# A change to a kernel

A Trainium2 kernel in raw Bass. Each change is traced through the code before it is run; then its result is given, and at the end why.

## The inputs

From the reference program:

~~~python
D_MODEL = 2048
BATCH = 1
SEQ = 256
DEPTH = 1
MLA_HEADS = 8
QK_NOPE = 128
QK_ROPE = 64
V_HEAD = 128
Q_LORA = 512
KV_LORA = 512
ROPE_THETA = 10000.0
SWA_Q_HEADS = 16
SWA_KV_HEADS = 2
SWA_GROUP = SWA_Q_HEADS // SWA_KV_HEADS
SWA_HEAD_DIM = 64
WINDOW = 128
BLOCK = 128
REL_BUCKETS = 32
REL_MAX_DIST = 128
MLP_HIDDEN = 4 * D_MODEL
EPS = 1e-6
MLA_WIDTH = MLA_HEADS * V_HEAD
SWA_WIDTH = SWA_Q_HEADS * SWA_HEAD_DIM
MIX_WIDTH = MLA_WIDTH + SWA_WIDTH
SWA_KV_WIDTH = SWA_KV_HEADS * SWA_HEAD_DIM
IN_WIDTH = Q_LORA + KV_LORA + QK_ROPE + SWA_WIDTH + 2 * SWA_KV_WIDTH
IN_SPLIT_POINTS = (
    Q_LORA,
    Q_LORA + KV_LORA,
    Q_LORA + KV_LORA + QK_ROPE,
    Q_LORA + KV_LORA + QK_ROPE + SWA_WIDTH,
    Q_LORA + KV_LORA + QK_ROPE + SWA_WIDTH + SWA_KV_WIDTH,
)
SGU_WIDTH = D_MODEL // 2
SGU_CHUNK = 128
SGU_GROUPS = 8
SGU_GROUP_DIM = SGU_WIDTH // SGU_GROUPS
HY_WIDTH = D_MODEL // 2
HY_ORDER = 2
HY_SHORT = 3
HY_EMB = 33
HY_BANDS = (HY_EMB - 1) // 2
def setup_inputs(seed=0):
    out = dict(first_inputs(seed))
    for name, value in second_inputs(seed + 1).items():
        if name != "x":
            out[name + "_2"] = value
    return out
def setup_inputs(seed=0):
    import zlib
    import numpy as np
    out = dict(_drawn_inputs(seed))
    spreads = {}
    factors = {'attn_norm': 3.325,
     'q_a_norm': 8.0,
     'kv_a_norm': 6.016,
     'sinks': 8.0,
     'b_ada_2': 8.0,
     'b_in_2': 8.0,
     'sgu_ln_g_2': 192.368,
     'sgu_ln_b_2': 200.0,
     'sgu_b_2': 200.0,
     'hy_conv_w_2': 2.876,
     'hy_conv_b_2': 8.0,
     'hy_w1_2': 7.767,
     'hy_b1_2': 8.0,
     'hy_w2_2': 6.526,
     'hy_b2_2': 8.0,
     'hy_freq_2': 8.0,
     'hy_w3_2': 5.813,
     'hy_skip_2': 2.994,
     'w_branch_b_2': 2.927,
     'b_o_2': 200.0,
     'ln1_b_2': 2.831,
     'b_m1_2': 8.0,
     'b_m2_2': 8.0,
     'ln2_b_2': 2.749,
     'sgu_w_2': 3.071}
    for name, (base, spread) in spreads.items():
        noise = np.random.default_rng([zlib.crc32(name.encode()), seed]).standard_normal(out[name].shape)
        drawn = base * np.exp(spread * noise) if base else spread * noise
        out[name] = __import__('jax').numpy.asarray(drawn.astype(out[name].dtype))
    for name, factor in factors.items():
        out[name] = (out[name] * factor).astype(out[name].dtype)
    return out
~~~

## The kernel

This version passes the check below. Parts that the changes do not touch are left out, as marked.

~~~python
import math
from contextlib import ExitStack
import concourse.bass as bass
import numpy as np
from concourse import mybir
F32 = mybir.dt.float32
F32R = mybir.dt.float32r
I32 = mybir.dt.int32
BF16 = mybir.dt.bfloat16
ALU = mybir.AluOpType
ACT = mybir.ActivationFunctionType
AX = mybir.AxisListType
P = 128
D = 2048
S = 256
NB = S // P
DC = D // P
Q_LORA = 512
KV_LORA = 512
# ... lines 20 to 23 left out
SWH = 16
SWD = 64
NPAIR = SWH // 2
# ... lines 27 to 31 left out
ALPHA = 2.0 ** 0.25
# ... lines 33 to 35 left out
TILE = 2048
RING = 5
HIGH = 3
T_IN, T_KR, T_QB, T_KVB, T_WOUT = 0, 18, 19, 22, 26
T_MLP1 = 42
T_Z = 170
T_BA, T_BB, T_WO, T_MLP2 = 242, 250, 258, 274
SWA_0, MLA_0 = 9, T_WOUT
LAST = (T_Z - 1, T_MLP2 - 1, 401)
FIRST = (T_Z, T_MLP2)
# ... lines 46 to 57 left out
U_IN, U_QB, U_KVB, U_WOUT, U_MLP1, U_Z = 0, 10, 16, 22, 30, 78
U_BA, U_BB, U_WO, U_MLP2, U_END = 114, 122, 130, 134, 182
# ... lines 60 to 66 stand in the diff
COND_STEPS = (*COND_STEPS, *(T_MLP2 + QT + UPT + 2 * i for i in range(N_ADA - len(COND_STEPS))))
EARLY = len(COND_MLP1) + len(COND_Z)
assert len(COND_STEPS) == N_ADA and EARLY + len(COND_LATE) == 80
WOUT_ORDER = [(n, k) for n in range(4) for k in range(2)] + [(0, 2), (1, 2), (0, 3), (1, 3), (2, 2), (2, 3), (3, 2), (3, 3)]
def stream_order():
    order, a = [("w", w) for w in range(T_MLP1 + 2)], 0
# ... lines 73 to 79 left out
ORDER = stream_order()
WHERE = {what: n for n, what in enumerate(ORDER)}
# ... lines 82 to 91 stand in the diff
    if w == T_KR:
        return "narrow", U_IN + 9, 0
    if w < T_QB:
        return "cross", U_IN + w // 2, 8 * (w % 2)
    if w < T_KVB:
        return "pair", U_QB + 2 * (w - T_QB), 0
    if w < T_KVB + 2:
        return "tok", U_KVB + w - T_KVB, 0
    if w < T_WOUT:
        return "pair", U_KVB + 2 * (w - T_KVB) - 2, 0
    if w < T_MLP1:
        n, kq = WOUT_ORDER[w - T_WOUT]
        return "tok", U_WOUT + n + (4 if kq >= 2 else 0), 4 * kq
    if T_Z <= w < T_BA:
        l = (0, 2, 1, 3)[w - T_Z] if w < T_Z + 4 else w - T_Z
        return "cross", U_Z + l // 2, 8 * (l % 2)
    if T_BA <= w < T_BB:
        return "whole", U_BA + w - T_BA, 0
    if T_BB <= w < T_WO:
        return "half", U_BA + w - T_BA, 0
    if T_WO <= w < T_MLP2:
        return "tok", U_WO + (w - T_WO) // 4, 4 * ((w - T_WO) % 4)
    t0, u0 = (T_MLP1, U_MLP1) if w < T_Z else (T_MLP2, U_MLP2)
    q, l = divmod(w - t0, QT)
    if w < t0 + 4:
        l = (0, 2, 1, 3)[l]
    if l < UPT:
        return "up", u0 + QU * q + l // 2, 8 * (l % 2)
    return "tok", u0 + QU * q + UPU + (l - UPT) // 4, 4 * (l % 4)
def begins(w):
    kind, u, k0 = job(w)
    return kind in ("whole", "half", "pair", "narrow") or k0 == 0 or T_WOUT <= w < T_MLP1 and k0 == 8
def ends(w):
    kind, u, k0 = job(w)
# ... lines 126 to 128 left out
        return k0 in (4, 12)
# ... lines 130 to 160 left out
def _program(nc, dram, out, ctx):
    names = {}
    def sem(name):
        if name not in names:
            names[name] = ctx.enter_context(nc.semaphore(name))
        return names[name]
    A0 = -(-nc.sbuf_base // 64) * 64
    ctx.enter_context(nc.sbuf_tensor("arena", [P, 53200], F32))
    def at(name, shape, dt, off):
        return nc.alloc_sbuf_tensor_at(name, shape, dt, offset=A0 + off)
    K = 1024
# ... lines 172 to 178 stand in the diff
    H = 112 * K
    hs = at("hs", [P, DC, 2 * S], F32R, H)
# ... lines 181 to 249 left out
    g1_row = at("g1_row", [P, D], F32, Z + 16 * K)
    g2_row = at("g2_row", [P, D], F32, Z + 16 * K)
    f_sum = at("f_sum", [P, NB, D], F32, Z + 24 * K)
    fn_row = at("fn_row", [P, D], F32, Z + 32 * K)
    bo_row = at("bo_row", [P, D], F32, Z + 24 * K)
# ... lines 255 to 272 left out
    mixs = at("mixs", [P, DC, 2 * S], F32R, H)
# ... lines 274 to 307 left out
    def f(ap):
        return ap.bitcast(F32)
    loaded = [sem(f"weights_loaded_{i}") for i in range(RING)]
    hi_ready, lo_ready = sem("hi_ready"), sem("lo_ready")
    tile_done = sem("tile_done")
    cross_ready, squared, act_hi = sem("cross_ready"), sem("squared"), sem("act_hi")
    psum_free = [sem(f"psum_free_{i}") for i in range(2)]
# ... lines 315 to 321 stand in the diff
    def summed(e, u, w):
        if T_QB <= w < T_KVB and u % 2 == 0:
            e.wait_ge(sem("half_done"), w - T_QB + 1)
        elif T_KVB + 2 <= w < T_WOUT and u % 2 == 0:
            e.wait_ge(sem("half_done"), w - T_QB - 1)
# ... lines 327 to 333 stand in the diff
        bank = turned_bank(4 + 2 * (n % 2))
        return bank if t is None else bank[:, :, t * P:t * P + P]
    def part_turned(p):
        return turned_part[:, p] if p < 4 else turned[:, p - 4]
    def part_xs(p, half):
        n, t = PARTS[p]
        a = half * S + (0 if t is None else t * P)
        return xs[:, 4 * n:4 * n + 4, a:a + (S if t is None else P)]
# ... lines 342 to 347 left out
    def block(n):
        return slice(512 * n, 512 * n + 512)
    blk = ctx.enter_context(nc.Block())
    @blk.sync
    def _(sp):
# ... lines 353 to 364 left out
        for t in range(NB):
            sp.dma_start(resid[:, t, :], dram["x"][:, t, :]).then_inc(sem("tokens_loaded"), 16)
        load(4)
        for n in range(RING, len(ORDER)):
            kind, k = ORDER[n - RING]
            if kind == "w":
                sp.wait_ge(tile_done, k + 1)
# ... lines 372 to 380 left out
    def _(pool):
# ... lines 382 to 415 left out
        pool.wait_ge(tile_done, T_Z)
        pool.dma_start(sgw[:], dram["sgw"]).then_inc(sem("sgu_loaded"), 16)
        pool.dma_start(sgb[:], dram["sgb"]).then_inc(sem("sgu_loaded"), 16)
        pool.wait_ge(sem("seam_turned"), since("f", "turned") + 6)
        pool.dma_start(parked, resid[:]).then_inc(sem("resid_moved"), 16)
# ... lines 421 to 434 left out
        pool.dma_start(resid[:], parked).then_inc(sem("resid_moved"), 16)
        pool.wait_ge(sem("resid_moved"), 32)
        pool.wait_ge(sem("conv_out"), 4)
        pool.dma_start(bo_row[:], dram["bo_row"]).then_inc(sem("rows_loaded"), 16)
        pool.wait_ge(sem("rows_loaded"), 16)
        pool.dma_start(fn_row[:], dram["fn_row"]).then_inc(sem("rows_loaded"), 16)
# ... lines 441 to 445 left out
        pool.dma_start(g1_row[:], gates[0:1].rearrange("a c p -> a (c p)").broadcast_to([P, D])).then_inc(
            sem("gate_loaded"), 16)
        pool.wait_ge(sem("gate_loaded"), 16)
        pool.wait_ge(evac_done, U_WO)
        pool.dma_start(bm_row[:], dram["bm_row"]).then_inc(sem("bm_loaded"), 16)
# ... lines 451 to 457 stand in the diff
        pool.wait_ge(sem("gate_stored"), 32)
        pool.dma_start(g2_row[:], gates[1:2].rearrange("a c p -> a (c p)").broadcast_to([P, D])).then_inc(
            sem("gate_loaded"), 16)
    @blk.tensor
    def _(pe):
        def weights_moved(w, rhs, k0, nj, u, off, first, last, ready):
            for j in range(nj):
# ... lines 465 to 467 left out
                for c in range(2):
                    a = off + (j * 2 + c) * P
                    o2 = acc(u)[:, c]
                    hi, lo = high(w)[:, a:a + P], w_lo[:, place(w) % RING, a:a + P]
# ... lines 472 to 475 left out
        def narrow(w, rhs, u):
            for k in range(DC):
                o2 = acc(u)[0:ROPE, 0]
                a = slice(k * ROPE, k * ROPE + ROPE)
                hi, lo = high(w)[:, a], w_lo[:, place(w) % RING, a]
# ... lines 481 to 484 left out
        def both_halves(w, rhs, k0, nj, u, first, last, ready, hook):
            for j in range(nj):
# ... lines 487 to 493 left out
                hi = [high(w)[:, (j * 2 + c) * P:(j * 2 + c) * P + P] for c in range(2)]
                lo = [w_lo[:, place(w) % RING, (j * 2 + c) * P:(j * 2 + c) * P + P] for c in range(2)]
# ... lines 496 to 498 left out
                for c in range(2):
                    mm = pe.matmul(out[c], hi[c], rhs[:, k, :], start=(first and j == 0), stop=end)
                if not end:
                    for c in range(2):
                        mm = pe.matmul(out[c][:, S:2 * S], lo[c], rhs[:, k, 0:S], start=False, stop=False)
            return mm
# ... lines 505 to 516 stand in the diff
                        o2 = ps[:, 2 * (u % 2) + t, :]
                        x_hi, x_lo = rhs[:, k, t * P:t * P + P], rhs[:, k, S + t * P:S + t * P + P]
                        pe.matmul(o2, x_hi, hi, start=False, stop=False)
                        pe.matmul(o2, x_lo, hi, start=False, stop=False)
                        mm = pe.matmul(o2, x_hi, lo, start=False, stop=(v == w and j == 3))
                    if t == 1:
                        mm.then_inc(tile_done, 1)
                if t == 0:
                    mm.then_inc(sem("half_done"), 1)
        def first_tiles(name, w):
            lo = since(name, "lo")
            pair = (w, w + 1)
            def high_part(v, k, t):
                u = job(v)[1]
                x = xs[:, k, :].rearrange("p (h t s) -> p h t s", h=2, t=2)[:, :, t, :]
                for c in range(2):
# ... lines 533 to 555 stand in the diff
                    for c in range(2):
                        a = (k * 2 + c) * P
                        mm = pe.matmul(ps[:, 2 * (u % 2) + c, S:2 * S], w_lo[:, place(v) % RING, a:a + P], xs[:, k, 0:S],
                                       start=False, stop=False)
                mm.then_inc(tile_done, 1)
        def turn_part(name, p):
            n, t = PARTS[p]
            if p in (0, 2):
                pe.wait_ge(sem("seam_normed"), since(name, "normed") + p // 2 + 1)
            else:
                pe.wait_ge(sem("seam_scaled"), since(name, "scaled") + {1: 1, 3: 2, 4: 3, 5: 4}[p])
            turn_block(n, 4 + 2 * (n % 2), range(NB) if t is None else (t,)).then_inc(sem("seam_turned"), 1)
        def tokens_moved(w, rhs, k0, u, first, last):
            for j in range(4):
                k = k0 + j
                a = j * 512
                hi, lo = high(w)[:, a:a + 512], w_lo[:, place(w) % RING, a:a + 512]
# ... lines 573 to 579 left out
        def tile(w, rhs, ready=None, hook=None):
            kind, u, k0 = job(w)
            first = begins(w)
            pe.wait_ge(lo_ready, w + 1)
            if first and u >= 2:
                pe.wait_ge(psum_free[u % 2], u // 2)
            if kind == "pair":
                weights_moved(w, rhs, 0, 4, u, 0, True, True, ready).then_inc(sem("half_done"), 1)
                if hook is not None:
                    hook()
                if u + 1 >= 2:
                    pe.wait_ge(psum_free[(u + 1) % 2], (u + 1) // 2)
                mm = weights_moved(w, rhs, 0, 4, u + 1, 1024, True, True, ready)
            elif kind == "tok":
                if ready is not None:
                    pe.wait_ge(*ready(k0 // 4))
                mm = tokens_moved(w, rhs, k0, u, first, ends(w))
            elif kind == "narrow":
                mm = narrow(w, rhs, u)
            elif kind in ("up", "cross", "whole"):
                mm = both_halves(w, rhs, k0, 8, u, first, ends(w), ready, hook)
            else:
                if hook is not None:
                    weights_moved(w, rhs, k0, 4, u, 0, first, False, ready)
                    hook()
                    mm = weights_moved(w, rhs, k0 + 4, 4, u, 1024, False, ends(w), ready)
                else:
                    mm = weights_moved(w, rhs, k0, 8, u, 0, first, ends(w), ready)
            mm.then_inc(tile_done, 1)
        def stats(src, n, first, last, bank=4):
# ... lines 610 to 813 left out
                    mm.then_inc(sem("spectrum_made"), 1)
# ... lines 815 to 824 stand in the diff
                    tile(w, xs, rhs_ready if w < t0 + 4 else None)
                    if after is not None and w == t0:
                        after()
                elif l < UPT + 4:
                    tile(w, hs, lambda g: (evac_done, u0 + QU * q + 2 * (g + 1)))
                else:
                    tile(w, hs)
                if t0 == T_MLP1:
                    filter_work(w - T_MLP1)
                if w == T_MLP2 + 2 * QT + 20:
                    pe.wait_ge(sem("gate_column"), 1)
                    turn_gate(80).then_inc(sem("gate_turned"), 1)
        def turn_out(n, t):
            if n < 2:
                pe.wait_ge(sem("seam_normed"), since("ln2", "normed") + 2 * t + n + 1)
            else:
                pe.wait_ge(sem("seam_scaled"), since("ln2", "scaled") + 2 * t + n - 1)
            if n == 3 and t == 0:
                pe.wait_ge(psum_free[(U_END - 1) % 2], (U_END - 1) // 2 + 1)
            mm = turn_block(n, (4, 6, 0, 2)[n], (t,))
            if t == 1:
                mm.then_inc(sem("seam_turned"), 1)
        mlp(T_MLP1, U_MLP1, lambda h: (sem("m_lo"), h // 2 + 1), after=lambda: m_turn(3))
# ... lines 848 to 871 left out
        def back(i):
            pe.wait_ge(sem("y_made"), i + 1)
            for c in range(4):
                for j in range(2):
                    for m in range(2):
# ... lines 877 to 886 stand in the diff
                stats(sq[:, 1], 1, True, True, bank=4 + j).then_inc(sem("v_summed"), 1)
# ... lines 888 to 919 left out
                turn_gate(32).then_inc(sem("gate_turned"), 1)
# ... lines 921 to 932 stand in the diff
    @blk.scalar
    def _(act):
# ... lines 935 to 943 stand in the diff
            m = columns_of(w)
            act.activation(high(w)[:, 0:m], stage[:, n % RING, 0:m], ACT.Copy).then_inc(hi_ready, 1)
# ... lines 946 to 952 left out
        def square_last(t):
            act.wait_ge(*((evac_done, U_Z) if t else (sem("first_half_added"), 1)))
            act.wait_ge(sem("block_squared"), 7 + t)
            act.activation(junk[:, t], resid[:, t, block(3)], ACT.Square, accum_out=sums[:, t, 3:4]).then_inc(
# ... lines 957 to 962 left out
        def token_root(a=slice(0, NB)):
            roots[1] += 1
            act.wait_ge(sem("token_var_ready"), roots[1])
            act.activation(root_[:, a], var[:, a], ACT.Sqrt).then_inc(sem("token_root_ready"), 1)
# ... lines 967 to 973 stand in the diff
                ins = act.activation(part_turned(p)[:, i], part_bank(p)[:, i], ACT.Identity,
                                     bias=mod[:, sh + k:sh + k + 1], scale=mod[:, sc + k:sc + k + 1])
# ... lines 976 to 983 stand in the diff
            if name == "f":
                return act.activation(a, a, ACT.Copy, scale=r_tok[:, t:t + 1])
            return act.activation(a, a, ACT.Identity, bias=rt[:, t:t + 1], scale=r_tok[:, t:t + 1])
        def into_stage(name, sh, sc, w):
            if name == "f":
                square_last(0)
            token_root(slice(0, 1))
# ... lines 991 to 1000 stand in the diff
            scale_part(name, 2, 1).then_inc(sem("seam_scaled"), 1)
            upper(name, 2, sh, sc)
            part_hi(name, 2)
            upper(name, 3, sh, sc)
            part_hi(name, 3)
            split(w + 2)
# ... lines 1007 to 1016 left out
        for g in range(4):
            act.wait_ge(sem(f"x_loaded_{g}"), 16)
            for i in range(4 * g, 4 * g + 4):
                act.activation(xin[:, i, 0:S], xraw[:, i, S:2 * S], ACT.Copy, scale=col("attn_norm", i)).then_inc(
# ... lines 1021 to 1031 left out
        def take_turned(b):
# ... lines 1033 to 1035 left out
            act.activation(prob_t[:, 0:4], ps[:, 6, :].rearrange("p (a b) -> p a b", b=P), ACT.Copy).then_inc(
                sem("probs_t_ready"), 1)
            act.activation(prob_t[:, 4:6], ps[:, 7, 0:2 * P].rearrange("p (a b) -> p a b", b=P), ACT.Copy).then_inc(
                sem("probs_t_ready"), 1)
        def take_cross(u, w, dst):
            b = 2 * (u % 2)
            act.wait_ge(tile_done, w + 1)
# ... lines 1043 to 1053 stand in the diff
        def swa_out(b):
            act.wait_ge(sem("values_ready"), b + 1)
            act.activation(q_swa[:, b, :], ps[:, 6, 0:S], ACT.Copy).then_inc(sem("attn_out"), 1)
        for w in range(T_IN, T_QB):
# ... lines 1058 to 1060 left out
            if w != 1:
                split(w + 2)
            if 0 < b < NPAIR:
                softmax_exp(b)
                act.activation(st[:, 22:26], st[:, 18:22], ACT.Exp).then_inc(sem("sink_exp"), 1)
# ... lines 1066 to 1071 stand in the diff
            if 1 <= b <= NPAIR:
                swa_out(b - 1)
            if w == 0:
                split(3)
                act.wait_ge(sem("tokens_loaded"), 16 * NB)
                for t in range(NB):
                    act.activation(aside[:, t], resid[:, t, :], ACT.Square, accum_out=sums[:, t, 0:1]).then_inc(
# ... lines 1079 to 1081 left out
            if w == SWA_0 - 1:
                softmax_exp(0)
                act.activation(st[:, 22:26], st[:, 18:22], ACT.Exp).then_inc(sem("sink_exp"), 1)
# ... lines 1085 to 1094 stand in the diff
                take_cross(job(w)[1], w, in_cross)
        def c_row_out(i):
            act.wait_ge(sem("c_rows"), i + 1)
            act.activation((r_q, r_kv)[i][:], ps[:, 4 + i, 0:S], ACT.Copy).then_inc(sem("c_taken"), 1)
        for w in range(T_QB, T_WOUT):
# ... lines 1100 to 1105 left out
            if w == T_QB + 2:
                act.wait_ge(tile_done, T_QB)
                act.wait_ge(sem("attn_out"), NPAIR)
                act.activation(xin[:, 0:NH, 0:S], q_swa[:], ACT.Copy).then_inc(sem("swa_hi"), 1)
            if w == T_QB + 1:
                act.wait_ge(sem("rope_spread"), 1)
                act.activation(k_rope[:], ps[:, 7, :].rearrange("p (c s) -> p c s", c=2), ACT.Copy).then_inc(
# ... lines 1113 to 1122 left out
        def head_take_turned(h):
            act.wait_ge(sem("head_turned"), h + 1)
            i = 3 * (h % 2)
            act.activation(prob_t[:, i:i + 3], ps[:, 6, 0:3 * P].rearrange("p (a b) -> p a b", b=P),
                           ACT.Copy).then_inc(sem("head_probs_t"), 1)
        def head_hi(h):
            act.wait_ge(sem("head_valued"), h + 1)
            act.activation(xin[:, NH + h, 0:S], ps[:, 7, 0:S], ACT.Copy).then_inc(sem("head_hi"), 1)
# ... lines 1131 to 1153 left out
        def take_up(u, w):
            i = up_count(u)
            b = 2 * (u % 2)
            act.wait_ge(tile_done, w + 1)
# ... lines 1158 to 1160 left out
            act.activation(tev[:, u % 2], ps[:, b:b + 2, S:2 * S], ACT.Copy).then_inc(cross_ready, 1)
            j = i % UPU
# ... lines 1163 to 1169 stand in the diff
            a = w - T_MLP1
            if a == 18:
                act.wait_ge(sem("hid_arg"), 1)
                act.activation(hid[0:64, :], hid_a[0:64, :], ACT.Sin).then_inc(sem("hid_sin"), 1)
            if a == 21:
# ... lines 1175 to 1177 left out
                act.activation(hid_k[:], hid[:], ACT.Copy).then_inc(sem("hid_hi"), 1)
            for i in range(4):
                if w == filter_tile(i) - 4:
                    act.wait_ge(sem("w3_loaded"), 64 * (i + 1))
                    act.activation(w3_hi[:], w3[:], ACT.Copy).then_inc(sem("w3_high"), 1)
# ... lines 1183 to 1187 left out
            for i in range(4):
                if w == filter_tile(i) + 6:
# ... lines 1190 to 1192 left out
                    act.activation(k_made[:, 1:4:2], ps[:, 5:8:2, :], ACT.Copy).then_inc(sem("odd_taken"), 1)
# ... lines 1194 to 1239 left out
        for w in range(T_Z, T_BA):
# ... lines 1241 to 1259 left out
            if ends(w):
# ... lines 1261 to 1268 left out
                else:
                    act.activation(tev[:, u % 2], ps[:, b:b + 2, S:2 * S], ACT.Copy).then_inc(cross_ready, 1)
# ... lines 1271 to 1278 left out
            if w in (T_Z + 19, T_Z + 21):
                j = (w - T_Z - 19) // 2
                act.wait_ge(sem("vn_turned"), j + 1)
                act.activation(vn_tok[:, j].rearrange("p (a b) -> p a b", a=2), ps[:, 6:8, :], ACT.Copy).then_inc(
                    sem("vn_taken"), 1)
            if w == T_Z + 29:
                act.wait_ge(sem("gated"), 1)
                act.activation(y_a[:, :, 0:S], z_v[:], ACT.Copy).then_inc(sem("ya_hi"), 1)
        def take_yb(half):
            act.wait_ge(sem("conv_out"), 3 + half)
            act.wait_ge(tile_done, T_BA)
            act.activation(y_b[:, 4 * half:4 * half + 4, 0:S], z_h[:, 4 * half:4 * half + 4, :],
                           ACT.Copy).then_inc(sem("yb_hi"), 1)
        def take_gate(i):
# ... lines 1293 to 1295 left out
            act.activation(gate_t[:], ps[0:DC, 6, 0:P], ACT.Copy).then_inc(sem("gate_taken"), 1)
# ... lines 1297 to 1305 left out
        def mix_hi(u):
            act.wait_ge(sem("mix_ready"), u - U_BB + 1)
            c = 2 * (u - U_BB)
            act.activation(mixs[:, c:c + 2, 0:S], tev[:, u % 2], ACT.Copy).then_inc(sem("mix_hi"), 1)
        for w in range(T_BB, T_WO):
            split(w + 2)
# ... lines 1312 to 1318 stand in the diff
        for w in range(T_MLP2, N_TILES):
            if T_MLP2 < w < N_TILES - 2:
                split(w + 2)
            kind, u, _ = job(w)
# ... lines 1323 to 1326 left out
        for t in range(NB):
            token_root(slice(t, t + 1))
            for n in (2, 3):
                scale_part("ln2", n, t).then_inc(sem("seam_scaled"), 1)
        for n in range(4):
            act.wait_ge(sem("seam_turned"), since("ln2", "turned") + n + 1)
# ... lines 1333 to 1343 left out
    def _(dve):
        done = [0]
        def link(ins):
            ins.then_inc(sem("vec_step"), 1)
            done[0] += 1
            dve.wait_ge(sem("vec_step"), done[0])
        tt, ts, stt = dve.tensor_tensor, dve.tensor_scalar, dve.scalar_tensor_tensor
        def split(w):
            slot = place(w) % RING
            dve.wait_ge(hi_ready, w + 1)
            m = columns_of(w)
            tt(w_lo[:, slot, 0:m], stage[:, slot, 0:m], f(high(w)[:, 0:m]), ALU.subtract).then_inc(lo_ready, 1)
        def rsqrt(bank, n, eps, dst, k):
            link(ts(va[:], ps[:, bank, 0:S], 1.0 / n, eps, ALU.mult, ALU.add))
            dve.nop().then_inc(sem("var_ready"), 1)
# ... lines 1359 to 1416 left out
        def softmax_norm(b, swa):
            prob = prob_of(b)
            dve.wait_ge(sem("exp_done"), 4 * (b + 1))
            if swa:
                dve.wait_ge(sem("sink_exp"), b + 1)
                link(tt(st[:, 14:18], st[:, 14:18], st[:, 22:26], ALU.add))
            link(dve.reciprocal(st[:, 26:30], st[:, 14:18]))
            r = st[:, 26:30].rearrange("p (h j) -> p h j", h=2)
            tt(prob[:, :, 0:P], prob[:, :, 0:P], r[:, :, 0:1].broadcast_to([P, 2, P]), ALU.mult)
            tt(prob[:, :, P:3 * P], prob[:, :, P:3 * P], r[:, :, 1:2].broadcast_to([P, 2, 2 * P]),
               ALU.mult).then_inc(sem("probs_ready"), 1)
        def latent(i):
            for c in range(LC):
                dve.wait_ge(sem("c_hi"), LC * i + c + 1)
                dst = (c_q, c_kv)[i]
                ins = stt(dst[:, c, S:2 * S], c_raw[:, 4 * i + c, :], col(("q_a_norm", "kv_a_norm")[i], c),
                          f(dst[:, c, 0:S]), ALU.mult, ALU.subtract)
            ins.then_inc(sem("latent_split"), 1)
        def fold_latent(i):
            dve.wait_ge(sem("c_squared"), i + 1)
            link(tt(sqf[:, 0:2], sqf[:, 0:2], sqf[:, 2:4], ALU.add))
            tt(sqf[:, 0], sqf[:, 0], sqf[:, 1], ALU.add).then_inc(sem("c_folded"), 1)
# ... lines 1439 to 1443 left out
        def positions():
# ... lines 1445 to 1451 left out
            tt(rel_part[:, 2], rel[:, 0], rel_part[:, 1], ALU.subtract).then_inc(sem("rel_split"), 1)
        def chunk_steps(ch):
# ... lines 1454 to 1460 left out
            stt(steps[:, ch % 2], pq, col("thr"), pk, ALU.subtract, ALU.is_ge).then_inc(sem("steps_ready"), 1)
# ... lines 1462 to 1477 left out
        for w in range(T_IN, T_QB):
            b = w - SWA_0
            if 0 < b < NPAIR:
                softmax_max(b, SWA_SCALE, bias[:, 2 * b:2 * b + 2, :], True)
# ... lines 1482 to 1488 stand in the diff
            if w == 2:
# ... lines 1490 to 1493 left out
            if w == 3:
                dve.wait_ge(sem("rx_spread"), 1)
                link(dve.tensor_copy(r_x[:], ps[:, 7, 0:S]))
                dve.nop().then_inc(sem("rx_taken"), 1)
                dve.wait_ge(cross_ready, 1)
                t = in_cross[:, 0]
                took(tt(t, acc(U_IN), t, ALU.add), U_IN)
# ... lines 1501 to 1506 stand in the diff
                summed(dve, u, w)
# ... lines 1508 to 1512 left out
            if w == SWA_0 - 2:
# ... lines 1514 to 1528 stand in the diff
        def head_max(h):
# ... lines 1530 to 1533 left out
            stt(prob, ps[:, 4 + h % 2, 0:3 * P], MLA_SCALE, mask[:], ALU.mult, ALU.add).then_inc(
# ... lines 1535 to 1600 left out
        for w in range(T_WOUT, T_MLP1):
# ... lines 1602 to 1611 left out
            if i == 14:
# ... lines 1613 to 1615 left out
                dve.nop().then_inc(sem("cond_made"), 1)
# ... lines 1617 to 1623 left out
        def condition(w):
            n = place(w) + 1
            kind, a = ORDER[n] if n < len(ORDER) else ("w", 0)
            if kind == "a":
                dve.wait_ge(loaded[n % RING], 16 * (n // RING + 1))
                src = stage[:, n % RING, :]
                stt(src, src, 1.0, cond[:], ALU.mult, ALU.mult, accum_out=mod[:, a:a + 1]).then_inc(ada_mac, 1)
        def take_up(u, second):
# ... lines 1632 to 1636 left out
            if second:
                k = 2 * i - 2 * 4 * UPU
                stt(t[:, 0], main[:, 0], col("b_m1", k), t[:, 0], ALU.add, ALU.add)
                took(stt(t[:, 1], main[:, 1], col("b_m1", k + 1), t[:, 1], ALU.add, ALU.add), u)
            else:
                took(tt(t, main, t, ALU.add), u)
            stt(t, t, 0.0, t, ALU.max, ALU.mult).then_inc(squared, 1)
            dve.wait_ge(act_hi, i + 1)
# ... lines 1645 to 1652 stand in the diff
                dve.wait_ge(sem("block_squared"), 4)
# ... lines 1654 to 1656 left out
            a = w - T_MLP1
# ... lines 1658 to 1663 left out
            if a == 22:
                dve.wait_ge(sem("hid_hi"), 1)
                tt(hid_k[64:P, :], hid[64:P, :], f(hid_k[64:P, :]), ALU.subtract).then_inc(sem("hid_split"), 1)
            for i in range(4):
                if w == filter_tile(i) - 3:
                    dve.wait_ge(sem("w3_high"), i + 1)
                    tt(w3_lo[:], w3[0:64], f(w3_hi[0:64]), ALU.subtract).then_inc(sem("w3_split"), 1)
# ... lines 1671 to 1677 left out
                if w == filter_tile(i) + 6:
                    dve.wait_ge(sem("odd_taken"), i + 1)
                    link(tt(k_made[:, 0:4:2], ps[:, 4:8:2, :], k_made[:, 1:4:2], ALU.add))
                    tt(k_made[:, 1:4:2], ps[:, 4:8:2, :], k_made[:, 1:4:2], ALU.subtract).then_inc(
# ... lines 1682 to 1684 left out
                if w == filter_tile(i) + 3:
                    tt(h_sd[:, 1], filt[:, 0], filt[:, 1], ALU.subtract).then_inc(sem("filters_added"), 1)
# ... lines 1687 to 1719 left out
        def gate_step(i, t, row):
            u = (U_MLP2, U_END)[i - 1] - 1
            last_wait(i, t)
            ins = tt(step_t[:, t], ps[:, 2 * (u % 2) + t, :], row[:, block(3)], ALU.mult)
            if t == 0:
                link(ins)
            else:
                took(ins, u)
        def gate_add(t):
            a = resid[:, t, block(3)]
            link(tt(a, a, step_t[:, t], ALU.add))
        def gate_stats(t):
            link(dve.bn_stats(moments[:, t, 3, :], resid[:, t, block(3)]))
            link(dve.bn_aggr(mean_var[:, t, :], moments[:, t]))
            if t == 1:
                dve.nop().then_inc(evac_done, 1)
        def root_of(name, t):
# ... lines 1737 to 1744 left out
            dve.nop().then_inc(sem("seam_rooted"), 1)
        def normed(name, n, t):
# ... lines 1747 to 1752 left out
        def lower(name, p, sh, sc):
            dve.wait_ge(sem("seam_turned"), since(name, "turned") + p + 1)
            n = PARTS[p][0]
            for i in range(2):
                k = 4 * n + i
                ins = ts(part_turned(p)[:, i], part_bank(p)[:, i], mod[:, sc + k:sc + k + 1], mod[:, sh + k:sh + k + 1],
# ... lines 1759 to 1764 stand in the diff
            if name == "f":
                add_scaled(0)
            else:
                gate_step(1, 0, g1_row)
                gate_add(0)
# ... lines 1770 to 1796 stand in the diff
            lower(name, 5, sh, sc)
            part_lo(name, 5)
        into_stage("f", 0, 16, T_Z)
        def join(i):
            dve.wait_ge(sem("odd_taken"), 4 + i + 1)
            link(tt(v_spec[:, 0:4:2], ps[:, 4:8:2, :], v_spec[:, 1:4:2], ALU.add))
            tt(v_spec[:, 1:4:2], ps[:, 4:8:2, :], v_spec[:, 1:4:2], ALU.subtract).then_inc(sem("u_taken"), 1)
# ... lines 1804 to 1813 left out
        def even_odd(i):
            tt(v_spec[:, 0:2], y_spec[:, 0:4:2], y_spec[:, 1:4:2], ALU.add)
            tt(v_spec[:, 2:4], y_spec[:, 0:4:2], y_spec[:, 1:4:2], ALU.subtract).then_inc(sem("y_made"), 1)
# ... lines 1817 to 1909 left out
        def yb_lo(half):
            dve.wait_ge(sem("yb_hi"), half + 1)
            tt(y_b[:, 4 * half:4 * half + 4, S:2 * S], z_h[:, 4 * half:4 * half + 4, :],
               f(y_b[:, 4 * half:4 * half + 4, 0:S]), ALU.subtract).then_inc(sem("yb_split"), 1)
# ... lines 1914 to 1928 left out
        def mix_lo(u):
            c = 2 * (u - U_BB)
            dve.wait_ge(sem("mix_hi"), u - U_BB + 1)
            tt(mixs[:, c:c + 2, S:2 * S], tev[:, u % 2], f(mixs[:, c:c + 2, 0:S]), ALU.subtract).then_inc(evac_done, 1)
        for w in range(T_BB, T_WO):
# ... lines 1934 to 1942 left out
            took(tt(t, acc(u), gate_b[:, c:c + 2, :], ALU.mult), u)
# ... lines 1944 to 1951 stand in the diff
                mix_lo(U_WO - 2)
                mix_lo(U_WO - 1)
            if w == T_WO + 12:
                second_scale()
# ... lines 1956 to 1976 stand in the diff
                    ins = tt(step_t[:, t], ps[:, 2 * (u % 2) + t, :], g1_row[:, b], ALU.mult)
                took(ins, u)
                for t in range(NB):
                    ins = tt(resid[:, t, b], resid[:, t, b], step_t[:, t], ALU.add)
# ... lines 1981 to 1984 left out
        for w in range(T_MLP2, N_TILES):
# ... lines 1986 to 1990 left out
            if w == T_MLP2 + 4:
                dve.wait_ge(sem("rows_loaded"), 64)
                dve.wait_ge(sem("seam_turned"), since("ln1", "turned") + 6)
# ... lines 1994 to 2046 left out
            dve.wait_ge(sem("seam_turned"), since("ln2", "turned") + n + 1)
# ... lines 2048 to 2068 left out
def lay_out(a):
# ... lines 2070 to 2072 left out
    pair = np.arange(SWH).reshape(2, NPAIR).T.reshape(-1)
# ... lines 2074 to 2086 left out
    def mlp(up, down):
        up, down = up[0], down[0]
        for q in range(4):
            t = tiles_of(up[:, q * D:(q + 1) * D], 8, D)
            yield by_halves(t) if q == 0 else t
            yield token_tiles(down[q * D:(q + 1) * D])
    first = np.concatenate([tiles_of(w_in, 9, D), kr, tiles_of(w_qb, 6, Q_LORA), v_b, tiles_of(k_b, 4, KV_LORA),
# ... lines 2094 to 2101 left out
    at = np.array([place(i) for i in range(N_TILES)])
# ... lines 2103 to 2137 left out
    before = np.where(k > q, 0.0, MASKED).astype(f32)
# ... lines 2139 to 2145 left out
    return {
# ... lines 2147 to 2149 left out
        "fn_row": np.tile(a["final_norm"].reshape(1, D), (P, 1)),
        "bo_row": np.tile(a["b_o_2"].reshape(1, D), (P, 1)),
# ... lines 2152 to 2182 left out
~~~

## The check

Each version is built for the chip and then run in the instruction-level simulator with its race detector on. The run must end, and the outputs must be finite and agree with the reference within bounds. A version can fail by a data race, a semaphore race, a deadlock, NaN or inf, wrong values, a read of memory that it has not written, or a refusal by the build. The simulator fills memory that was never written with NaN and refuses most reads of bytes that still belong to an earlier tile.

## Change 1, to the kernel above

~~~diff
--- before.py
+++ after.py
@@ -60,7 +60,7 @@
 QT, QU = 32, 12
 UPT, UPU = 16, 8
 N_ADA = 96
-COND_MLP1 = (*range(2, 25, 2), 26, 28, 32, 34, 36, 38, 40, 44, 46, 48, 50, 54, 56, 58, 60, 62, *range(64, 125, 2))
+COND_MLP1 = (*range(2, 25, 2), 26, 28, 32, 34, 36, 38, 40, 44, 46, 48, 50, 52, 54, 56, 58, 60, 62, *range(64, 123, 2))
 COND_Z = (4, 6, 14, 18, 20, 22)
 COND_LATE = tuple(range(T_BA - 4, T_WO + 10, 2))
 COND_STEPS = (*(T_MLP1 + a for a in COND_MLP1), *(T_Z + a for a in COND_Z), *COND_LATE)
@@ -82,10 +82,10 @@
 def place(w):
     return WHERE["w", w]
 def slot_of(w):
-    return (w - (w > T_Z) - (w > T_MLP2)) % HIGH
+    return (w - (w >= LAST[0]) - (w >= LAST[1])) % HIGH
 def freed(w):
-    for first in FIRST:
-        if first < w <= first + HIGH:
+    for last in LAST[:2]:
+        if last < w <= last + HIGH:
             return w - HIGH
     return w - HIGH + 1
 def job(w):
@@ -172,7 +172,7 @@
     stage = at("stage", [P, RING, TILE], F32, 0)
     w_lo = at("w_lo", [P, RING, TILE], F32R, 0)
     w_hi = at("w_hi", [P, HIGH, TILE], F32R, 40 * K)
-    w_first = at("w_first", [P, TILE], F32R, 144 * K + 32 * K)
+    w_last = at("w_last", [P, TILE], F32R, 144 * K + 32 * K)
     xs = at("xs", [P, DC, 2 * S], F32R, 64 * K)
     out_t = at("out_t", [P, DC, S], F32, 64 * K)
     resid = at("resid", [P, NB, D], F32, 96 * K)
@@ -315,7 +315,7 @@
     evac_done = sem("evac_done")
     ada_mac = sem("ada_mac")
     def since(name, what):
-        return {"normed": 2, "scaled": 4, "rooted": 2}.get(what, 6) * ("f", "ln1", "ln2").index(name)
+        return {"normed": 2, "scaled": 4, "rooted": 2, "lo": 7}.get(what, 6) * ("f", "ln1", "ln2").index(name)
     def acc(u):
         b = 2 * (u % 2)
         return ps[:, b:b + 2, 0:S]
@@ -327,7 +327,7 @@
         else:
             e.wait_ge(tile_done, w + 1)
     def high(w):
-        return w_first[:] if w in FIRST else w_hi[:, slot_of(w), :]
+        return w_last[:] if w in LAST[:2] else w_hi[:, slot_of(w), :]
     PARTS = ((0, 0), (1, 0), (0, 1), (1, 1), (2, None), (3, None))
     def part_bank(p):
         n, t = PARTS[p]
@@ -451,7 +451,7 @@
         pool.wait_ge(evac_done, U_MLP2)
         pool.dma_start(lg_row[:], dram["lg_row"]).then_inc(sem("rows_loaded"), 16)
         pool.wait_ge(sem("rows_loaded"), 48)
-        pool.wait_ge(tile_done, T_MLP2 + 1)
+        pool.wait_ge(tile_done, T_MLP2)
         pool.dma_start(lb_row[:], dram["lb_row"]).then_inc(sem("rows_loaded"), 16)
         pool.wait_ge(sem("gate_taken"), 2)
         pool.dma_start(gates[1], gate_t[:]).then_inc(sem("gate_stored"), 16)
@@ -505,12 +505,14 @@
         def last_tiles(w, rhs, hook):
             u = job(w)[1]
             for t in range(NB):
-                for v in (w - 1, w):
+                for v in (w - 2, w - 1, w):
                     if t == 0:
                         pe.wait_ge(lo_ready, v + 1)
                     for j in range(4):
-                        if hook is not None and t == 1 and v == w and j == 3:
-                            hook()
+                        if t == 1 and (v, j) == (w - 1, 3):
+                            hook(0)
+                        if t == 1 and (v, j) == (w, 0):
+                            hook(1)
                         k = job(v)[2] + j
                         a = j * 512
                         hi, lo = high(v)[:, a:a + 512], w_lo[:, place(v) % RING, a:a + 512]
@@ -533,23 +535,22 @@
                     o2 = ps[:, 2 * (u % 2) + c, :].rearrange("p (h t s) -> p h t s", h=2, t=2)[:, :, t, :]
                     a = (k * 2 + c) * P
                     pe.matmul(o2, high(v)[:, a:a + P], x, start=(k == 0 and t == 0), stop=False)
-            for g in range(2):
-                for v in pair:
-                    if g == 0:
-                        pe.wait_ge(hi_ready, v + 1)
-                        u = job(v)[1]
-                        pe.wait_ge(psum_free[u % 2], u // 2)
-                    pe.wait_ge(sem("seam_lo"), lo + g + 1)
-                    for k in range(4 * g, 4 * g + 4):
-                        high_part(v, k, 0)
+            for v in pair:
+                u = job(v)[1]
+                pe.wait_ge(hi_ready, v + 1)
+                pe.wait_ge(psum_free[u % 2], u // 2)
+                for k in range(8):
+                    if k % 4 == 0:
+                        pe.wait_ge(sem("seam_lo"), lo + k // 4 + 1)
+                    high_part(v, k, 0)
             turn_part(name, 2)
             turn_part(name, 3)
             for v in pair:
                 u = job(v)[1]
                 pe.wait_ge(lo_ready, v + 1)
                 for k in range(8):
-                    if k % 4 == 0:
-                        pe.wait_ge(sem("seam_lo"), lo + 3 + k // 4)
+                    if k in (0, 2, 4):
+                        pe.wait_ge(sem("seam_lo"), lo + 3 + k // 2)
                     if k == 4:
                         turn_part(name, 4 + v - w)
                     high_part(v, k, 1)
@@ -815,10 +816,10 @@
         def mlp(t0, u0, rhs_ready, after=None):
             for w in range(t0, t0 + 4 * QT):
                 q, l = divmod(w - t0, QT)
-                if w + 1 in LAST or w in FIRST:
+                if w + 1 in LAST or w + 2 in LAST or w in FIRST:
                     continue
                 if w in LAST:
-                    last_tiles(w, hs, (lambda: turn_part("f", 0)) if t0 == T_MLP1 else (lambda: turn_out(0, 0)))
+                    last_tiles(w, hs, (lambda p: turn_part("f", p)) if t0 == T_MLP1 else (lambda n: turn_out(n, 0)))
                 elif w - 1 in FIRST:
                     first_tiles("ln1", w - 1)
                 elif l < UPT:
@@ -877,10 +878,9 @@
                         mm = pe.matmul(conv_bank(c)[:, j * P:j * P + P], v_spec[:, 2 * j + m, c * P:c * P + P],
                                        idft[:, m, j * P:j * P + P], start=(m == 0), stop=(m == 1))
             mm.then_inc(sem("conv_made"), 1)
-        turn_part("f", 1)
         first_tiles("f", T_Z)
         for w in range(T_Z + 2, T_BA):
-            tile(w, xs, (lambda h: (sem("seam_lo"), since("f", "lo") + h // 2 + 3)) if w < T_Z + 4 else None)
+            tile(w, xs, (lambda h: (sem("seam_lo"), since("f", "lo") + h // 2 + 4)) if w < T_Z + 4 else None)
             if w in (T_Z + 10, T_Z + 14):
                 j = (w - T_Z - 10) // 4
                 pe.wait_ge(sem("v_folded"), j + 1)
@@ -921,12 +921,11 @@
         pe.wait_ge(sem("yb_split"), 2)
         for w in range(T_BB, T_WO):
             tile(w, y_b)
-        for w in range(T_WO, T_MLP2 - 2):
+        for w in range(T_WO, T_MLP2 - 3):
             tile(w, mixs, (lambda g: (evac_done, U_BB + 2 * (g + 1))) if w < T_WO + 4 else None)
-        last_tiles(T_MLP2 - 1, mixs, lambda: turn_part("ln1", 0))
-        turn_part("ln1", 1)
-        mlp(T_MLP2, U_MLP2, lambda h: (sem("seam_lo"), since("ln1", "lo") + h // 2 + 3))
-        for n in range(1, 4):
+        last_tiles(T_MLP2 - 1, mixs, lambda p: turn_part("ln1", p))
+        mlp(T_MLP2, U_MLP2, lambda h: (sem("seam_lo"), since("ln1", "lo") + h // 2 + 4))
+        for n in (2, 3):
             turn_out(n, 0)
         for n in range(4):
             turn_out(n, 1)
@@ -935,9 +934,9 @@
         def split(w):
             n = place(w)
             act.wait_ge(loaded[n % RING], 16 * (n // RING + 1))
-            if w == FIRST[0]:
+            if w == LAST[0]:
                 act.wait_ge(sem("spectrum_stored"), 64)
-            elif w == FIRST[1]:
+            elif w == LAST[1]:
                 act.wait_ge(sem("rows_used"), 1)
             elif w >= HIGH:
                 act.wait_ge(tile_done, freed(w))
@@ -967,7 +966,7 @@
         def upper(name, p, sh, sc):
             act.wait_ge(sem("seam_turned"), since(name, "turned") + p + 1)
             if p >= 4:
-                act.wait_ge(sem("seam_lo"), since(name, "lo") + 2 * p - 6)
+                act.wait_ge(sem("seam_lo"), since(name, "lo") + (2 if p == 4 else 5))
             n = PARTS[p][0]
             for i in (2, 3):
                 k = 4 * n + i
@@ -976,8 +975,10 @@
             ins.then_inc(sem("seam_upper"), 1)
         def part_hi(name, p):
             act.wait_ge(sem("seam_upper"), since(name, "upper") + p + 1)
-            act.wait_ge(sem("seam_lower"), since(name, "lower") + p + 1)
-            act.activation(part_xs(p, 0), part_turned(p), ACT.Copy).then_inc(sem("seam_hi"), 1)
+            if p != 2:
+                act.wait_ge(sem("seam_lower"), since(name, "lower") + p + 1)
+            c = slice(2 if p == 2 else 0, 4)
+            act.activation(part_xs(p, 0)[:, c], part_turned(p)[:, c], ACT.Copy).then_inc(sem("seam_hi"), 1)
         def scale_part(name, n, t):
             act.wait_ge(sem("seam_rooted"), since(name, "rooted") + t + 1)
             a = resid[:, t, block(n)]
@@ -991,10 +992,11 @@
             scale_part(name, 1, 0).then_inc(sem("seam_scaled"), 1)
             upper(name, 0, sh, sc)
             part_hi(name, 0)
+            upper(name, 1, sh, sc)
+            part_hi(name, 1)
+            split(w + 1)
             if name == "f":
                 square_last(1)
-            upper(name, 1, sh, sc)
-            part_hi(name, 1)
             token_root(slice(1, 2))
             scale_part(name, 2, 0)
             scale_part(name, 1, 1).then_inc(sem("seam_scaled"), 1)
@@ -1043,11 +1045,12 @@
             if u >= 2:
                 act.wait_ge(evac_done, u - 1)
             act.activation(dst[:, u % 2], ps[:, b:b + 2, S:2 * S], ACT.Copy).then_inc(cross_ready, 1)
-        def latent(i):
+        def latent_square(i):
             act.wait_ge(evac_done, U_IN + 7 + 2 * i)
             if i:
                 act.wait_ge(sem("c_summed"), 1)
             act.activation(sqf[:], c_raw[:, 4 * i:4 * i + 4, :], ACT.Square).then_inc(sem("c_squared"), 1)
+        def latent_hi(i):
             for c in range(LC):
                 act.activation((c_q, c_kv)[i][:, c, 0:S], c_raw[:, 4 * i + c, :], ACT.Copy,
                                scale=col(("q_a_norm", "kv_a_norm")[i], c)).then_inc(sem("c_hi"), 1)
@@ -1066,6 +1069,7 @@
             if 0 < b < NPAIR and ends(w - 1):
                 take_cross(job(w - 1)[1], w - 1, in_cross)
             if w == T_KR - 1:
+                latent_hi(0)
                 take_cross(job(w)[1], w, in_cross)
                 act.activation(warm[:], ones[:, 0:2], ACT.Sqrt)
                 token_root()
@@ -1085,10 +1089,11 @@
                 act.wait_ge(sem("vs_turned"), 1)
                 act.activation(vs_tok[:], ps[:, 7, 0:S].rearrange("p (a b) -> p a b", b=P), ACT.Copy).then_inc(
                     sem("vs_taken"), 1)
-            if w == T_KR - 4:
-                latent(0)
+            if w == T_KR - 2:
+                latent_square(0)
             if w == T_KR:
-                latent(1)
+                latent_square(1)
+                latent_hi(1)
             if w < SWA_0 and ends(w):
                 if w == 1:
                     act.wait_ge(sem("x_squared"), NB)
@@ -1163,7 +1168,8 @@
             act.wait_ge(squared, i + 1)
             act.activation(hs[:, 2 * j:2 * j + 2, 0:S], tev[:, u % 2], ACT.Copy).then_inc(act_hi, 1)
         for w in range(T_MLP1, T_Z):
-            split(w + 2)
+            if w < T_Z - 1:
+                split(w + 2)
             if w == T_MLP1:
                 square_block(3, U_MLP1)
                 m_hi(3)
@@ -1312,7 +1318,8 @@
             if w > T_BB:
                 mix_hi(U_BB + w - T_BB - 1)
         for w in range(T_WO, T_MLP2):
-            split(w + 2)
+            if w < T_MLP2 - 1:
+                split(w + 2)
             if w == T_WO:
                 mix_hi(U_WO - 1)
         into_stage("ln1", 48, 64, T_MLP2)
@@ -1482,7 +1489,7 @@
             if w == 0:
                 chunk_steps(0)
             split(w + 2)
-            if 0 <= b < NPAIR:
+            if 0 < b < NPAIR:
                 softmax_norm(b, True)
             if 0 < b < NPAIR and ends(w - 1):
                 take_in(job(w - 1)[1])
@@ -1501,6 +1508,8 @@
                 tt(k_swa[:], t[:, 0, :], r_x[:], ALU.mult)
                 tt(v_swa[:], t[:, 1, :], r_x[:], ALU.mult).then_inc(evac_done, 1)
             _, u, _ = job(w)
+            if w == T_KR - 1:
+                fold_latent(0)
             if 1 < w < SWA_0 and ends(w) or w == T_KR - 1:
                 take_in(u)
             if w == T_KR:
@@ -1514,15 +1523,13 @@
                 link(ts(ang[:], pos_f[:], col("inv"), None, ALU.mult))
             if w == SWA_0 - 1:
                 softmax_max(0, SWA_SCALE, bias[:, 0:2, :], True)
+                softmax_norm(0, True)
             if w == SWA_0 + 2:
                 turn_back(sin[:], ang[:], turns[:], 0.0, sem("angle_ready"))
             if w == SWA_0 + 4:
                 turn_back(cos[:], ang[:], turns[:], 0.25, sem("angle_ready"))
-            if w == T_KR - 4:
+            if w == T_KR - 1:
                 latent(0)
-            if w == T_KR - 3:
-                fold_latent(0)
-            if w == T_KR - 1:
                 latent_root(0)
         fold_latent(1)
         latent(1)
@@ -1645,8 +1652,9 @@
             tt(hs[:, 2 * j:2 * j + 2, S:2 * S], t, f(hs[:, 2 * j:2 * j + 2, 0:S]), ALU.subtract).then_inc(
                 evac_done, 1)
         for w in range(T_MLP1, T_Z):
-            split(w + 2)
-            condition(w + 2)
+            if w < T_Z - 1:
+                split(w + 2)
+                condition(w + 2)
             if w == T_MLP1:
                 m_lo(3)
             if w == T_MLP1 + 1:
@@ -1759,6 +1767,16 @@
                          ALU.mult, ALU.add)
             ins.then_inc(sem("seam_lower"), 1)
         def part_lo(name, p):
+            if p == 2:
+                a = slice(0, 2)
+                link(dve.tensor_copy(part_xs(p, 0)[:, a], part_turned(p)[:, a]))
+                tt(part_xs(p, 1)[:, a], part_turned(p)[:, a], f(part_xs(p, 0)[:, a]), ALU.subtract).then_inc(
+                    sem("seam_lo"), 1)
+                a = slice(2, 4)
+                dve.wait_ge(sem("seam_hi"), since(name, "hi") + p + 1)
+                tt(part_xs(p, 1)[:, a], part_turned(p)[:, a], f(part_xs(p, 0)[:, a]), ALU.subtract).then_inc(
+                    sem("seam_lo"), 1)
+                return
             dve.wait_ge(sem("seam_hi"), since(name, "hi") + p + 1)
             tt(part_xs(p, 1), part_turned(p), f(part_xs(p, 0)), ALU.subtract).then_inc(sem("seam_lo"), 1)
         def into_stage(name, sh, sc, w):
@@ -1770,27 +1788,25 @@
                 gate_stats(0)
             root_of(name, 0)
             normed(name, 0, 0)
+            lower(name, 0, sh, sc)
+            lower(name, 1, sh, sc)
+            part_lo(name, 0)
             if name == "ln1":
-                split(w)
-            lower(name, 0, sh, sc)
-            if name == "f":
+                gate_step(1, 1, g1_row)
+                part_lo(name, 1)
+                gate_add(1)
+                gate_stats(1)
+            else:
+                part_lo(name, 1)
                 add_scaled(1)
-            else:
-                gate_step(1, 1, g1_row)
-            part_lo(name, 0)
-            lower(name, 1, sh, sc)
-            if name == "ln1":
-                gate_add(1)
-            part_lo(name, 1)
-            if name == "ln1":
-                gate_stats(1)
             root_of(name, 1)
             normed(name, 0, 1)
             for p in (2, 3):
                 lower(name, p, sh, sc)
+                if p == 2:
+                    link(dve.nop())
                 part_lo(name, p)
-            if name == "ln1":
-                split(w + 1)
+            split(w + 1)
             lower(name, 4, sh, sc)
             split(w + 2)
             part_lo(name, 4)
@@ -1944,8 +1960,19 @@
             tt(t, t, mixacc[:, c:c + 2, :], ALU.add).then_inc(sem("mix_ready"), 1)
         def moment(t, n):
             return dve.bn_stats(moments[:, t, n, :], resid[:, t, block(n)])
+        def residual_row(n):
+            b = block(n)
+            tt(bo_row[:, b], bo_row[:, b], g1_row[:, b], ALU.mult)
+            for t in range(NB):
+                ins = stt(resid[:, t, b], resid[:, t, b], ALPHA, fn_row[:, b], ALU.mult, ALU.mult)
+            link(ins)
+        def residual_bias(n):
+            b = block(n)
+            for t in range(NB):
+                ins = tt(resid[:, t, b], resid[:, t, b], bo_row[:, b], ALU.add)
+            link(ins)
         for w in range(T_WO, T_MLP2):
-            if w < T_MLP2 - 2:
+            if w < T_MLP2 - 1:
                 split(w + 2)
                 condition(w + 2)
             if w == T_WO:
@@ -1956,21 +1983,19 @@
             _, u, k0 = job(w)
             n = u - U_WO
             b = block(n)
-            if k0 == 4:
+            if k0 == 4 and n < 3:
                 if n == 0:
                     dve.wait_ge(sem("rows_loaded"), 32)
                     dve.wait_ge(sem("resid_moved"), 32)
                     dve.wait_ge(sem("gate_loaded"), 16)
-                tt(bo_row[:, b], bo_row[:, b], g1_row[:, b], ALU.mult)
-                for t in range(NB):
-                    ins = stt(resid[:, t, b], resid[:, t, b], ALPHA, fn_row[:, b], ALU.mult, ALU.mult)
-                link(ins)
-                if n == 3:
-                    dve.nop().then_inc(sem("rows_used"), 1)
-            if k0 == 8:
-                for t in range(NB):
-                    ins = tt(resid[:, t, b], resid[:, t, b], bo_row[:, b], ALU.add)
-                link(ins)
+                residual_row(n)
+            if k0 == 8 and n < 3:
+                residual_bias(n)
+            if w == T_WO + 10:
+                residual_row(3)
+                dve.nop().then_inc(sem("rows_used"), 1)
+            if w == T_WO + 11:
+                residual_bias(3)
             if ends(w) and w not in LAST:
                 summed(dve, u, w)
                 for t in range(NB):
~~~

### Trace

1. The hunks, in order.
- `COND_MLP1`: 52 in, 124 out.
- `slot_of`, `freed`, `w_last`, `high`: the spare weight buffer passes from tiles 170, 274 to `LAST[:2]` = 169, 273.
- `since`: "lo" counts 7 per seam.
- pool: `lb_row` waits `tile_done` 274, not 275.
- `last_tiles`: three tiles, `hook(0)`, `hook(1)`.
- `first_tiles`: loop order, `seam_lo` waits.
- `mlp` and PE tail: skips `w + 2 in LAST`; turns move into hooks; `seam_lo` +4.
- ACT `split`, `upper`, `part_hi`, `into_stage`: new waits; `split(w + 1)` moves in.
- ACT `latent` cut in two and moved; loops drop their last `split`.
- DVE: `softmax_norm(0)`, `fold_latent(0)`, `latent(0)` moved; last `split`/`condition` guarded.
- DVE `part_lo` p == 2; `into_stage` reordered, `link(dve.nop())` added.
- DVE `residual_row`, `residual_bias`, `rows_used` moved.

2. Conditioning count. Old: 12 + 14 + 31 = 57. New: 12 + 15 + 30 = 57. The assert holds. The dropped `condition(171)` needs an "a" entry after tile 171; `COND_Z` starts at tile 174, so nothing is lost, taking the steps as tile numbers (`stream_order` is partly left out).

3. Slots. 166→1, 167→2, 168→0, 169→`w_last`, 170→169%3=1, 171→2, 172→0. Tile 170 overwrites 166's slot, needs `tile_done` 167; `freed(170)` = 167. 171 needs 168, gets 168; 172 needs 169, gets 169; 173 (slot 1) needs 171, gets 171. Second seam: 270→2, 271→0, 272→1, 274→2, 275→0, 276→1; `freed` gives 271, 272, 273, each exact. Tiles 399, 400, 401 take slots 1, 2, 0, distinct. `lb_row` now waits for tile 273, the last reader of `w_last`.

4. Can the three-tile `last_tiles` starve? Tile 167 needs `lo_ready` up to 170 before `tile_done` 168. `split(169)` is issued at w = 167; its load waits for the stream entry five places back, at the latest a tile before 167. ACT's `split(170)` waits 167, already met. `split(171)` waits 168, raised at t == 1 after v = 167, before `hook(0)`, and it now stands after `part_hi(name, 1)`. At 273, ACT waits `rows_used` at w = 271; DVE raises it at w = 268. DVE's `split(274)`, `split(275)` are each still issued once. The first matmul of 167 has k0 = 4, so `start=False` remains right. No cycle appears.

5. Hooks. `hook(0)` waits `seam_normed` +1, `hook(1)` waits `seam_scaled` +1. Both derive from the t == 0 half (`half_done`): DVE `add_scaled(0)`/`gate_step(1, 0, ...)`, `root_of`, `normed`; ACT `token_root`, `scale_part(name, 1, 0)`. None needs t == 1 finished. For "ln2", `turn_out(1, 0)` waits `seam_normed` +2; lines 1994 to 2046 that raise it are left out. The turns write banks 4 and 6 while the sums use banks 0 to 3.

6. `seam_lo` counts. Increments: p0→1, p1→2, p2→3 and 4, p3→5, p4→6, p5→7; seven in all, as `since` says. `first_tiles` t = 0: k 0 waits 1, k 4 waits 2. t = 1: k 0 waits 3 (chunks 0, 1), k 2 waits 4 (chunks 2, 3, after `seam_hi`), k 4 waits 5. `upper` p = 4 writes `turned[:, 0]` after 2 as before; p = 5 waits 5, the old 4 renumbered. `rhs_ready` +4 matches the shift by one. All increments come from DVE.

7. Latents. ACT at w = 16: `latent_square(0)` waits `evac_done` 7, unit 6, taken by DVE before. ACT w = 17: `latent_hi(0)` follows that wait on the same queue. DVE w = 17: `fold_latent(0)` waits `c_squared` 1, `latent(0)` waits `c_hi` 1..4; both are raised earlier in ACT order without needing DVE's w = 17. `sqf` reuse for i = 1 keeps `c_summed`. When PE reads `c_folded` is in left-out lines. `softmax_norm(0)` waits `exp_done` 4 and `sink_exp` 1, which ACT raises at w = 8 after `softmax_max(0)`.

8. Residual rows. At w = 268: k0 = 4·((268−258)%4) = 8, n = 2, so `residual_bias(2)` then `residual_row(3)`, which links on a real instruction. `residual_bias(3)` at 269 reads `bo_row` and `resid` after that link. The nop for `rows_used` follows a satisfied wait.

9. `into_stage` on DVE. `lower(0)`, `lower(1)` wait `seam_turned` +1, +2, raised by the hooks. `part_lo(0)` waits `seam_hi` +1; `part_hi(0)` waited `seam_lower`, so the chain covers DVE's own writes. `gate_step(1, 1, ...)` ends in `took(ins, u)`, whose body is left out; `gate_add(1)` reads `step_t[:, 1]` after `part_lo(1)`.

10. Part 2. `lower(name, 2, ...)` writes `part_turned(2)[:, 0]` and `[:, 1]` with two `ts` on DVE, the last carrying `.then_inc(sem("seam_lower"), 1)`. The new `dve.tensor_copy(part_xs(p, 0)[:, a], part_turned(p)[:, a])` with a = 0:2 reads exactly those bytes next. What orders them? Before, the path was `seam_lower` → ACT `part_hi` → `seam_hi` → DVE. Now `part_hi` skips `seam_lower` for p == 2, and DVE reaches the copy before any `seam_hi` wait. No one on DVE waits `seam_lower`.

11. The one thing between is `link(dve.nop())`: the nop increments `vec_step`, and DVE waits for that value. The Trainium skill, PSUM page, states that a nop is a sequencer instruction that waits only for earlier instructions to be dispatched, so its increment is no completion signal. In `rsqrt` the order is `link(real instruction)` and then the nop; here the nop follows unlinked `ts` writes. The Trainium skill, VectorE page, adds that a same-engine read after write is not safe without a semaphore, and measured stale tail columns in a following `tensor_copy`. The second `ts` writes `[:, 1]`, and the copy is the next engine instruction. The read is unordered, at seam "f" and again at "ln1".

12. Rest of part 2. The first subtract reads `part_xs(2, 0)[:, 0:2]` after the link on the copy, which is a real instruction. The second subtract reads `[:, 2:4]` after `seam_hi` +3, which follows `seam_upper`. ACT writes chunks 2:4 and DVE 0:2, disjoint. ACT `upper` and DVE `lower` share bank 4 in unchanged code. The copy writes an F32R tile from DVE, as the printed subtracts into `xs` do; whether `tensor_copy` has its own dtype check, the Trainium skill does not say.

13. Weighing. Counts, slots and waits close in steps 2 to 9, with no cycle in printed lines. The certain fault is step 11: `tensor_copy` reads `turned_part[:, 2, 0:2]` with no completion wait on the `ts` that wrote it, on every schedule. The forecast is a data race in SBUF at the first seam, near tile 170; a deadlock or refusal from left-out lines ranks below it.

Verdict before the run: it fails with a data race (chance of passing: 17 in 100).

### Result

The version failed with a data race.

~~~text
RaceCondition: Single-core race (core 0)
READ(turned_part_131) without proper synchronization with prior op WRITE(turned_part_131) which is DVE instruction #728, but this READ is only synchronized with DVE instructions through #727.
Prior Instruction I-18644 : DVE TensorScalarPtr wait:S[seam_turned]>=3 out=[dt.float32@turned_part_131_set+1024:[[2048, 128], [1, 128]]] in=[dt.float32@ps_set+2176:[[4096, 128], [1, 128]], dt.float32@mod_62_set+16:[[96, 128], [1, 1]], dt.float32@mod_62_set:[[96, 128], [1, 1]]] op0=AluOpType.mult reverse0=False op1=AluOpType.add reverse1=False apply_transpose=False is_tensor_scalar_addr=False is_scalar_tensor_tensor=False is_tensor_tensor_scan=False negate_second_output=False 
Current Instruction I-18648 : DVE TensorCopy wait:S[vec_step]>=130 out=[dt.float32r@xs_53_set+128:[[8192, 128], [512, 2], [1, 128]]] in=[dt.float32@turned_part_131_set+1024:[[2048, 128], [1, 256]]]  update:S[vec_step]++1
~~~

## Trying a fix

Step 11 found it. The unsynchronized write I-18644, #728, is the first `ts` of `lower(name, 2, ...)`; I-18648 is the `tensor_copy`, whose `vec_step` wait for 130 is met by the nop. A wait on `seam_lower`, raised by the second `ts`, must replace that nop for both seams.

~~~diff
--- before.py
+++ after.py
@@ -1805,5 +1805,5 @@
                 lower(name, p, sh, sc)
                 if p == 2:
-                    link(dve.nop())
+                    dve.wait_ge(sem("seam_lower"), since(name, "lower") + p + 1)
                 part_lo(name, p)
             split(w + 1)
~~~

`seam_lower` rises once per part, six per seam, so part 2 brings it to 3 or 9, just what `since(name, "lower") + p + 1` gives. The second `ts` completes after the first, so both writes are covered; DVE waits only for its own issued work, so no deadlock arises. `vec_step` stays consistent, since `link` counts both sides. The remaining risk is a second fault in the other moved steps that this one hid. Chance of passing: 77 in 100.

The patched version passed the check.

The run confirms that a wait on `seam_lower` orders the copy behind both writes of `lower(name, 2, ...)`, at both seams, and that no second fault shows in the check; the patched version was not run on a chip. This is a cure: the wait stands where the nop stood, and the rest of the change stays. No other printed place needs mending, and its other hunks were not tested alone.

## Why change 1 failed

The rule is in the Trainium skill, "PSUM — Partial Sum Buffer": completion is signalled by an increment on the producing engine instruction, or on a drain behind it, and not by one on a trailing nop. Before the change, ACT's `part_hi` waited for `seam_lower`, and DVE read part 2 only after `seam_hi`. On a chip, where "VectorE: DVE Perf Modes" says that one intervening DVE op removes the staleness, the exposed writer is the second `ts`, not the first (not run).

The trace in hindsight. Steps 10 and 11 decided it. Step 11 stressed the second `ts`; the message names the first. Step 10's "No one on DVE waits `seam_lower`" held for the failing version; the patched version adds that wait.

Step 2's counts are false: the middle list of `COND_MLP1` has 16 entries before and 17 after, so the sums are 12 + 16 + 31 = 59 and 12 + 17 + 30 = 59, not 57; with 6 in `COND_Z` and 15 in `COND_LATE` they give the 80 of the assert, so its conclusion stands. Step 12's "share bank 4" does not fit the sizes: a turned block is 4 chunks of 256 fp32, two banks, so DVE `lower` reads chunks 0, 1 in bank 4 and ACT `upper` reads chunks 2, 3 likely in the next bank (`turned_bank` itself is left out). For the same reason the turns of step 5 likely fill banks 4 to 7, still apart from banks 0 to 3.

Steps 2, 4, 5, 7 and 9 rested on left-out lines (`stream_order`, the stream loads, the "ln2" `seam_normed` raisers, the `c_folded` reader, `took`). The patched version keeps all of them and passed, so in the simulator there is no deadlock and the F32R `tensor_copy` of step 12 builds; the slot and `seam_lo` counts of steps 3 and 6 raised no fault either. The failing run stopped at seam "f", so it did not show the repeat at "ln1"; the patched version passed through both.

To carry over. When a read moves onto the engine that wrote the data and drops the cross-engine wait that used to order it, check that something else orders it: an increment on the writing instruction or on a later compute instruction of that engine (as the second `ts` covers the first here), waited for directly or through another engine, or an explicit drain of that engine before the read. An increment on a trailing nop does not signal that earlier unlinked writes have completed, unless a wait or an explicit drain that covers them stands before the nop.
